# A change to a kernel

A Trainium2 kernel in raw Bass. Each change is traced through the code before it is run; then its result is given, and at the end why.

## The inputs

From the reference program:

~~~python
D_MODEL = 2048
BATCH = 1
SEQ = 512
DEPTH = 1
CHUNK = 64
WINDOW = 128
WIN_CHUNKS = WINDOW // CHUNK
HEAD_DIM = 64
ATTN_WIDTH = D_MODEL // 2
N_Q_HEADS = ATTN_WIDTH // HEAD_DIM
N_KV_HEADS = 2
Q_PER_KV = N_Q_HEADS // N_KV_HEADS
KV_WIDTH = N_KV_HEADS * HEAD_DIM
POOL_WIDTH = D_MODEL - ATTN_WIDTH
POOL_WINDOWS = (2, 4, 8, 16)
N_POOL_GROUPS = len(POOL_WINDOWS)
POOL_GROUP = POOL_WIDTH // N_POOL_GROUPS
MIX_WIDTH = ATTN_WIDTH + POOL_WIDTH
MIX_IN = ATTN_WIDTH + 2 * KV_WIDTH + POOL_WIDTH
N_MEM = 256
X_HEADS = 4
X_HEAD_DIM = 128
X_WIDTH = X_HEADS * X_HEAD_DIM
N_GROUPS = 4
EXPERTS_PER_GROUP = 8
N_EXPERTS = N_GROUPS * EXPERTS_PER_GROUP
TOP_K = 2
D_FF_EXPERT = D_MODEL // 4
MOE_BLOCK = 128
EPS = 1e-6
NEG_INF = -1e30
kernel_name = "hybrid_swa_pool_memxattn_hmoe"
_drawn_inputs = setup_inputs
def setup_inputs(seed: int = 0) -> dict:
    key = jax.random.key(seed)
    ks = jax.random.split(key, 25)
    f32 = jnp.float32
    nrm = lambda k, shape, scale: jax.random.normal(k, shape, f32) * scale
    gain = lambda k, shape: 1.0 + 0.02 * jax.random.normal(k, shape, f32)
    L = DEPTH
    return {
        "x": nrm(ks[0], (BATCH, SEQ, D_MODEL), 1.0),
        "mem": nrm(ks[1], (BATCH, N_MEM, D_MODEL), 1.0),
        "mix_norm_g": gain(ks[2], (L, D_MODEL)),
        "w_in": nrm(ks[3], (L, D_MODEL, MIX_IN), D_MODEL ** -0.5),
        "q_norm_g": gain(ks[4], (L, HEAD_DIM)),
        "k_norm_g": gain(ks[5], (L, HEAD_DIM)),
        "sink_logits": nrm(ks[6], (L, N_Q_HEADS), 0.5),
        "pool_w": nrm(ks[7], (L, N_POOL_GROUPS, POOL_GROUP, POOL_GROUP), POOL_GROUP ** -0.5),
        "pool_scale": gain(ks[8], (L, POOL_WIDTH)),
        "w_out": nrm(ks[9], (L, MIX_WIDTH, D_MODEL), MIX_WIDTH ** -0.5),
        "xattn_norm_g": gain(ks[10], (L, D_MODEL)),
        "mem_norm_g": gain(ks[11], (L, D_MODEL)),
        "xq_w": nrm(ks[12], (L, D_MODEL, X_WIDTH), D_MODEL ** -0.5),
        "xkv_w": nrm(ks[13], (L, D_MODEL, 2 * X_WIDTH), D_MODEL ** -0.5),
        "xq_norm_g": gain(ks[14], (L, X_HEAD_DIM)),
        "xk_norm_g": gain(ks[15], (L, X_HEAD_DIM)),
        "xo_w": nrm(ks[16], (L, X_WIDTH, D_MODEL), X_WIDTH ** -0.5),
        "ffn_norm_g": gain(ks[17], (L, D_MODEL)),
        "router_group_w": nrm(ks[18], (L, D_MODEL, N_GROUPS), D_MODEL ** -0.5),
        "router_group_b": nrm(ks[19], (L, N_GROUPS), 0.01),
        "router_expert_w": nrm(ks[20], (L, N_GROUPS, D_MODEL, EXPERTS_PER_GROUP), D_MODEL ** -0.5),
        "router_expert_b": nrm(ks[21], (L, N_GROUPS, EXPERTS_PER_GROUP), 0.01),
        "expert_w_gate": nrm(ks[22], (L, N_EXPERTS, D_MODEL, D_FF_EXPERT), D_MODEL ** -0.5),
        "expert_w_up": nrm(ks[23], (L, N_EXPERTS, D_MODEL, D_FF_EXPERT), D_MODEL ** -0.5),
        "expert_w_down": nrm(ks[24], (L, N_EXPERTS, D_FF_EXPERT, D_MODEL), D_FF_EXPERT ** -0.5),
    }
def setup_inputs(seed=0):
    import zlib
    import numpy as np
    out = dict(_drawn_inputs(seed))
    spreads = {}
    factors = {'mix_norm_g': 2.712,
     'q_norm_g': 6.319,
     'k_norm_g': 8.0,
     'sink_logits': 3.421,
     'xattn_norm_g': 8.0,
     'mem_norm_g': 5.878,
     'xq_norm_g': 5.533,
     'xk_norm_g': 8.0,
     'router_group_b': 32.384,
     'router_expert_b': 47.192,
     'ffn_norm_g': 8.0}
    for name, (base, spread) in spreads.items():
        noise = np.random.default_rng([zlib.crc32(name.encode()), seed]).standard_normal(out[name].shape)
        drawn = base * np.exp(spread * noise) if base else spread * noise
        out[name] = jnp.asarray(drawn.astype(out[name].dtype))
    for name, factor in factors.items():
        out[name] = (out[name] * factor).astype(out[name].dtype)
    return out
~~~

## The kernel

This version passes the check below. Parts that the changes do not touch are left out, as marked.

~~~python
from contextlib import ExitStack
import concourse.bass as bass
from concourse import mybir
P = 128
F32 = mybir.dt.float32
I32 = mybir.dt.int32
F32R = mybir.dt.float32r
ALU = mybir.AluOpType
ACT = mybir.ActivationFunctionType
AX = mybir.AxisListType.X
ds = bass.ds
D = 2048
S = 512
NT = S // P
KD = D // P
# ... lines 16 to 20 left out
NCT = 18
# ... lines 22 to 27 left out
NE = NG * EPG
FF = 512
KF = FF // P
EPS = 1e-6
NEG = -1e30
SLOTS = 64
MORE = -(-S // SLOTS) - 1
NOVER = 2 * ((2 * S // (SLOTS + 1) + 1) // 2)
NBLK = NE + NOVER
TCOL = NBLK + 2
ABSENT = 1024
ROUND = 1.5 * 2.0 ** 29
CHK = 2048
TURN_BANKS = (2, 3, 6, 7)
POOL_BANKS = (4, 6, 7)
SCORE_BANKS = (0, 2, 1, 3)
LAST_BANKS = (6, 2, 6, 2, 4, 6, 2, 4)
NSLOT = 12
# ... lines 46 to 56 stand in the diff
        def sem(name):
            return ctx.enter_context(nc.semaphore(name))
        with ExitStack() as shared:
            shared.enter_context(nc.sbuf_tensor("slots_0_1", [P, 2 * CHK], F32))
            in_hi = shared.enter_context(nc.sbuf_tensor("w_in_high", [P, 2, KD // 2, P], F32R))
            in_lo = shared.enter_context(nc.sbuf_tensor("w_in_low", [P, 2, KD // 2, P], F32R))
            att_lo = shared.enter_context(nc.sbuf_tensor("attention_low", [P, KD // 2, S], F32R))
            w_hi = shared.enter_context(nc.sbuf_tensor("weight_high", [P, 4, 2, 512], F32R))
            w_lo = shared.enter_context(nc.sbuf_tensor("weight_low", [P, 4, 2, 512], F32R))
            top = shared.enter_context(nc.sbuf_tensor("slots_10_11", [P, 2, CHK], F32R))
        with ExitStack() as shared:
            shared.enter_context(nc.sbuf_tensor("slots_0_to_3", [P, 4 * CHK], F32))
# ... lines 69 to 73 left out
        ring = sb("weight_ring", [P, NSLOT * CHK])
# ... lines 75 to 77 left out
        with nc.sbuf_tensor("mix_high", [P, KD, S], F32R) as mix_hi:
# ... lines 79 to 82 left out
        H = sb("transposed_acts", [P, KD, S])
        with ExitStack() as shared:
# ... lines 85 to 87 left out
            spread = shared.enter_context(nc.sbuf_tensor("spread", [P, S], F32R))
            shared.enter_context(nc.sbuf_tensor("ramp_of_tokens", [P, S], F32))
            last_spread = shared.enter_context(nc.sbuf_tensor("last_spread", [P, S], F32R))
        with nc.sbuf_tensor("pool_low", [P, KD // 2, S], F32R) as pool_lo:
            pass
        PB = sb("proj_buffer", [P, NCT * S])
# ... lines 94 to 123 left out
        def slot(s):
            return ring[:, s * CHK:(s + 1) * CHK]
        hs = PB[:, 0:2 * D].rearrange("p (b d) -> p b d", b=2)
        proj = PB[:, :].rearrange("p (c s) -> p c s", s=S)
        qx = PB[:, 4096:6144].rearrange("p (h s) -> p h s", s=S)
        SX = PB[:, 6144:8192].rearrange("p (b n) -> p b n", b=2)
        wr = PB[:, 8192:8192 + KD * NCOL].rearrange("p (k c) -> p k c", c=NCOL)
        tri = PB[:, 8768:8896]
        tokf = PB[:, 8960:8960 + TCOL]
        gate = PB[:, 9024:9024 + TCOL]
        meta = PB[0:1, 9088:9088 + NOVER + 1].bitcast(I32)
        first_row = PB[0:1, 8768:8768 + 2 * SLOTS].bitcast(I32)
        ids = PB[0:NBLK, 9112:9112 + SLOTS].bitcast(I32)
        tramp = PB[:, 6656:7168]
        L = vx[:, :, :].rearrange("p m n -> p (m n)")[:, 512:512 + NT * (NG + 1) * EPG].rearrange("p (t c) -> p t c", t=NT)
        LT = [vx[:, 1, 256 + j * P:256 + (j + 1) * P] for j in range(2)]
        guT = ps[:, 1, :].rearrange("p (f n) -> p f n", n=P)
        whole = PB[:, 4096:5120].rearrange("p (b n) -> p b n", b=2)
        unused = PB[:, 5120:7168]
        vB = PB[:, 4096:5120].rearrange("p (e t c) -> p e t c", e=2, t=NT)
# ... lines 144 to 149 stand in the diff
        gu = PB[:, 8192:8192 + FF]
        last_act_t = PB[:, 8704:8704 + KF * SLOTS]
        scr = ring[:, NA * CHK:NSLOT * CHK]
        memx = scr[:, 0:4096].rearrange("p (t d) -> p t d", t=2)
        memT = scr[:, 4096:8192].rearrange("p (k m) -> p k m", m=NM)
        mem_hi = pool_lo[:, :, :].rearrange("p k s -> p (k s)").rearrange("p (k m) -> p k m", m=NM)
        mem_lo = w_hi[:, :, :, :].rearrange("p r k n -> p (r k n)").rearrange("p (k m) -> p k m", m=NM)
        kv_hi = [att_lo[:, :, :].rearrange("p k s -> p (k s)")[:, j * CHK:(j + 1) * CHK].rearrange("p (k n) -> p k n", n=XW)
                 for j in range(2)]
        kv_lo = [v_.rearrange("p (k n) -> p k n", n=XW) for v_ in
                 (w_lo[:, :, :, :].rearrange("p r k n -> p (r k n)")[:, CHK:2 * CHK], top[:, 0, :], top[:, 1, :])]
# ... lines 161 to 174 left out
        a_raw = scr[:, 12288:16384].rearrange("p (k s) -> p k s", s=S)
        dist = PB[:, 5120:5120 + WIN]
        mask = PB[:, 5376:5376 + WIN]
        def quarter(n, first, last):
            return ring[:, (4 + 2 * n) * CHK + first:(4 + 2 * n) * CHK + last]
# ... lines 180 to 182 left out
        junk = quarter(3, 3584, 4096)
        G_MIX, G_XAT, G_MEM, G_FFN = 0, KD, 2 * KD, 3 * KD
        G_POOL = 4 * KD
        G_Q, G_K, G_XQ, G_XK = (G_POOL + POOLT + j for j in range(4))
# ... lines 187 to 192 stand in the diff
        gain_in = sem("gain_in")
        small_in = sem("small_in")
        consts = sem("consts")
        eps_set = sem("eps_set")
# ... lines 197 to 205 left out
        h_turned = sem("h_turned")
# ... lines 207 to 298 left out
        ids_ready = sem("ids_ready")
        first_rows = [sem("first_block_rows"), sem("second_block_rows")]
        block_rows = sem("block_rows")
        ids_stored = sem("ids_stored")
        pair_ids_in = sem("pair_ids_in")
# ... lines 304 to 329 left out
        for half in range(2):
# ... lines 331 to 343 left out
        for n in range(4):
            for at, c in enumerate(OUT_ORDER):
                early.append(((at + 1) % 4, w_out_v[:, 4 * c:4 * c + 4, n * 512:(n + 1) * 512], 512))
# ... lines 347 to 349 left out
        SEQ_XO = len(early)
        UE = SEQ_XO - 1
        loads_before = []
        for n, (s, _, _) in enumerate(early):
            loads_before.append(sum(1 for m in range(n) if early[m][0] == s))
        before_xo = [sum(1 for e in early if e[0] == s) for s in range(NSLOT)]
        early_loads = [n + (s in (4, 6, 8, 10)) for s, n in enumerate(before_xo)]
        def wait_past(eng, semaphore, value):
            if not isinstance(value, int) or value > 0:
# ... lines 359 to 361 left out
        def chunk_landed(eng, n):
            eng.wait_ge(landed[early[n][0]], 16 * (loads_before[n] + 1))
        def xo_landed(eng, n):
            eng.wait_ge(landed[4 + 2 * n], 16 * early_loads[4 + 2 * n])
        rq = {}
        def carve(spec):
            at = 4096
            for name, shape in spec:
# ... lines 370 to 372 left out
                v = PB[:, at:at + n]
                if len(shape) == 2:
                    v = v.rearrange("p (a b) -> p a b", b=shape[1])
                elif len(shape) == 3:
                    v = v.rearrange("p (a b c) -> p a b c", b=shape[1], c=shape[2])
                rq[name] = v
                at += n
            assert at <= 8192, at
        carve([("m1", (NT, NG + 1)), ("m2", (NT, NG + 1)), ("cand", (NT * (NG + 1), EPG)), ("ti", (NT, NG + 1)),
# ... lines 382 to 385 left out
               ("inside", (NT, NE)), ("beyond", (NT, NE)), ("place", (NT, NE)), ("sel", (2, NT, NE)), ("at", (2, NT)),
# ... lines 387 to 395 left out
        def expert_unit(e, u):
            if u < 4:
                return (gate_v, up_v)[u % 2][ds(e, 1), :, u // 2, :].rearrange("e p m -> p (e m)")
            return down_v[ds(e, 1), :, u - 4, :].rearrange("e p m -> p (e m)")
        LAST_UNITS = [(e, u) for e in (NE - 2, NE - 1) for u in range(4)]
        LAST_UNITS += [(e, 4 + half) for half in range(2) for e in (NE - 2, NE - 1)]
        last_down_v = expert_w_down[0].rearrange("e (p f) n -> e p f n", f=KF)
        def part_of(i):
            return i % NT, i // NT
        def unit_slot(u):
            return (4, 0, 2, 6, 8, 10)[u]
        def unit(u):
            return ring[:, unit_slot(u) * CHK:(unit_slot(u) + 2) * CHK]
        grow = PB[0:NGR, 8192:8192 + P]
        @block.sync
        def _(sp):
            for t in range(2):
                sp.dma_start(memx[:, t, :], mem[0, t * P:(t + 1) * P, :]).then_inc(mem_in[t], 16)
            for r0, v in ((G_FFN, ffn_norm_g), (G_POOL, pool_scale)):
                sp.dma_start(grow[r0:r0 + v.shape[1] // P, :], v[0].rearrange("(k p) -> k p", p=P)).then_inc(gain_in, 16)
            for r0, v in ((G_Q, q_norm_g), (G_K, k_norm_g)):
                sp.dma_start(grow[r0:r0 + 1, 0:P].rearrange("a (c n) -> a c n", c=2),
                             v[0:1, :].unsqueeze(1).broadcast_to([1, 2, HD])).then_inc(gain_in, 16)
            sp.wait_ge(gain_in, 16 * 9)
            for n, (s, src, width) in enumerate(early):
                for t in {2: (0, 1), 3: (2,), 4: (3,)}.get(n, ()):
                    sp.dma_start(X[:, t, :], x[0, t * P:(t + 1) * P, :]).then_inc(x_in[t], 16)
                if n == SEQ_OUT + 1:
                    sp.wait_ge(halves_used, HALVES_IN)
                if n == SEQ_OUT + 3:
                    for t in range(NT):
                        sp.dma_start(X[:, t, :], x[0, t * P:(t + 1) * P, :]).then_inc(x_again, 16)
                last = [m for m in range(n) if early[m][0] == s]
                if last:
                    sp.wait_ge(used, last[-1] + 1)
                sp.dma_start(slot(s).rearrange("p (k n) -> p k n", n=width), src).then_inc(landed[s], 16)
            sp.wait_ge(halves_used, HALVES_IN + 32)
            for n in range(4):
                sp.dma_start(xo_raw[n], xo_v[:, :, n * 512:(n + 1) * 512]).then_inc(landed[4 + 2 * n], 16)
            for u in (1, 2, 0, 3, 4, 5):
                if u == 1:
                    sp.wait_ge(used, SEQ_XQ + 2)
                if u == 2:
                    sp.wait_ge(xq_done, NT)
                if u in (0, 3, 4, 5):
                    quarters_done = (0, 3, 4, 5).index(u) + 1
                    sp.wait_ge(o_done, 24 + quarters_done)
# ... lines 443 to 448 stand in the diff
                n = buf.shape[1]
                sp.dma_start(buf, expert_unit(0, 3)[:, at:at + n]).then_inc(first_up_in, 16)
                at += n
            def load_units(e, b, which):
                for u in which:
                    sp.wait_ge(used, b * 6 + (UE - 6 + u + 1))
# ... lines 455 to 471 stand in the diff
                    s = unit_slot(k % 6)
                    sp.wait_ge(used, (NE - 2) * 6 + (UE - 6 + k + 1))
                    if u >= 4:
                        rows = KF if k < 11 else 2
                        cols = unit(k % 6).rearrange("p (f n) -> p f n", n=1024)
                        of_half = slice((u - 4) * 1024, (u - 3) * 1024)
                        sp.dma_start(cols[:, 0:rows, :], last_down_v[e, :, 0:rows, of_half]).then_inc(landed[s], 16)
                        if k == 11:
                            sp.dma_start(cols[:, 2:KF, :], last_down_v[e, :, 2:KF, of_half]).then_inc(last_rows_in, 16)
                    elif k not in (6, 7):
                        sp.dma_start(unit(k % 6), expert_unit(e, u)).then_inc(landed[s], 16)
                    elif k == 7:
                        for piece in range(2):
                            for side in range(2):
                                part = slice(piece * CHK, (piece + 1) * CHK)
                                sp.dma_start(unit(side)[:, part], expert_unit(e, 2 + side)[:, part]
                                             ).then_inc(landed[unit_slot(side)] if piece == 0 else last_pieces_in[side], 16)
            with sp.If(more > 0):
                with sp.Fori(NE - 2, NE) as b:
                    load_expert(b, b)
                with sp.Fori(0, NOVER) as j:
                    e = sp.value_load(meta[0:1, ds(j, 1)], min_val=0, max_val=NE - 1)
                    load_expert(e, j + NE)
            for i in range(2 * NT):
                t, side = part_of(i)
                sp.wait_ge(sum_ready, i + 1)
                sp.dma_start(out[0, t * P:(t + 1) * P, side * 1024:(side + 1) * 1024],
                             X[:, t, side * 1024:(side + 1) * 1024]).then_inc(stored, 16)
            sp.wait_ge(stored, 16 * 2 * NT)
        @block.gpsimd
        def _(pool):
# ... lines 503 to 530 left out
            for i in range(6):
                part = (slice(4 * (i // 2) + 4, 4 * (i // 2) + 8), slice(i % 2 * P, (i % 2 + 1) * P))
# ... lines 533 to 542 left out
            pool.wait_ge(used, 8)
# ... lines 544 to 556 left out
            for h in range(NH):
                slope = 2.0 ** (-8.0 * (head_at(h) + 1) / NH)
                for at, n, col in WINDOW[h % 2]:
                    part = bias[:, h, at:at + n]
# ... lines 561 to 592 left out
            pool.wait_ge(used, SEQ_POOL + 1)
            link(g.memset(tri, 1.0))
            g.affine_select(out=tri, in_=tri, compare_op=ALU.is_gt, fill=0.0, base=0,
                            pattern=[[1, P]], channel_multiplier=-1).then_inc(tri_ready, 1)
            for grp in range(NG):
                pool.dma_start(wr[:, :, grp * EPG:(grp + 1) * EPG],
                               router_expert_w[0, grp].rearrange("(p k) e -> p k e", k=KD)).then_inc(router_in, 16)
# ... lines 600 to 633 stand in the diff
            with pool.If(more > 0):
                with pool.Fori(NE // 2, NBLK // 2) as it:
                    pair_columns(it)
        @block.scalar
        def _(act):
# ... lines 639 to 669 left out
            def memory_high(b, t):
                act.wait_ge(hT_ready, 4 * t + b + 1)
                part = (slice(4 * b, 4 * b + 4), slice(t * P, (t + 1) * P))
                a.activation(mem_hi[:, part[0], part[1]], memT[:, part[0], part[1]], ACT.Copy).then_inc(mem_hi_ready, 1)
            def kv_high(j):
                n = KV_CUT[j]
                chunk_landed(act, n)
                if j < 2:
                    act.wait_ge(h_turned, 8)
                else:
                    act.wait_ge(used, KV_CUT[j - 2] + 1)
# ... lines 681 to 692 left out
            def tile_high(v, half):
                s = v // 2 % 2
                if half == 0:
                    act.wait_ge(landed[s], 16 * (loads_before[SEQ_K + v // 2] + 1))
# ... lines 697 to 716 left out
            act.wait_ge(used, 4)
# ... lines 718 to 730 left out
            act.wait_ge(used, 4)
# ... lines 732 to 746 left out
            act.wait_ge(used, 8)
# ... lines 748 to 761 left out
            a.activation(vTp[:, CHUNK:CHUNK + S], ps[:, 5, :], ACT.Copy).then_inc(v_copied, 1)
# ... lines 763 to 794 left out
            def pool_high(m):
                if m < 7:
                    act.wait_ge(pool_done, m + 1)
                else:
                    act.wait_ge(used, SEQ_POOL + 1)
# ... lines 800 to 877 left out
            def scaled_rows(t):
                act.wait_ge(rstd_done, 10 + t + 1)
                if t < 2:
                    act.wait_ge(h_turned, 40)
                else:
                    act.wait_ge(h_turned, 4 * (t + 9))
# ... lines 884 to 928 left out
            def gate_act(b, units=4):
                act.wait_ge(used, b * 6 + (UE + units))
                a.activation(gu.rearrange("q (f p) -> q f p", p=P), ps[:, 0, :].rearrange("q (p f) -> q f p", f=KF),
# ... lines 932 to 936 left out
            def down_act(b, par, high=y_hi, units=6):
                act.wait_ge(used, b * 6 + (UE + units))
                for side in range(2):
                    rows = slice(side * SLOTS, (side + 1) * SLOTS)
                    a.activation(high[par * SLOTS:(par + 1) * SLOTS, 2 * side:2 * side + 2, :], ps[rows, 4:6, :], ACT.Copy,
                                 scale=gate[rows, ds(b, 1)]).then_inc(y_act, 1)
            def block_act(b, par):
                gate_act(b)
                down_act(b, par)
# ... lines 946 to 955 stand in the diff
            block_act(0, 0)
            block_act(1, 1)
            more = act.value_load(meta[0:1, NOVER:NOVER + 1], min_val=0, max_val=NOVER)
            with act.Fori(1, NE // 2 - 1) as it:
                b = it * 2
                block_act(b, 0)
                block_act(b + 1, 1)
            with act.If(more < 1):
                gate_act(NE - 2)
                gate_act(NE - 1, units=2)
                for d, (e, u) in enumerate(LAST_UNITS[8:]):
                    par, half = e - (NE - 2), u - 4
                    act.wait_ge(last_down, d + 1)
                    for side in range(2):
                        rows = slice(side * SLOTS, (side + 1) * SLOTS)
                        a.activation(last_hi[par * SLOTS:(par + 1) * SLOTS, 2 * half + side, :], ps[rows, 4 * (1 - par) + half, :],
                                     ACT.Copy, scale=gate[rows, e:e + 1]).then_inc(y_act, 1)
            with act.If(more > 0):
                with act.Fori(NE // 2 - 1, NBLK // 2) as it:
                    b = it * 2
# ... lines 976 to 978 left out
        def _(dve):
# ... lines 980 to 995 left out
            def turned(T, dstT, at, gcol):
                for b in range(4):
                    dve.wait_ge(h_turned, T * 4 + b + 1)
                    v.tensor_tensor(dstT[:, 4 * b:4 * b + 4, at:at + P],
# ... lines 1000 to 1006 left out
            for t in range(2):
                for b in range(4):
                    if t == 0 and b == 1:
                        scale_front(1, memx[:, 1, :])
                    dve.wait_ge(h_turned, t * 4 + b + 1)
# ... lines 1012 to 1015 left out
            def kv_low(j):
                n = KV_CUT[j]
                for half in range(2):
                    dve.wait_ge(kv_hi_ready, 2 * j + half + 1)
                    part = slice(2 * half, 2 * half + 2)
                    v.tensor_tensor(kv_lo[n % 3][:, part, :], chunk(n, XW)[:, part, :], kv_hi[j % 2][:, part, :].bitcast(F32),
                                    ALU.subtract).then_inc(kv_lo_ready, 1)
            def rows_turned(t, first=0, last=4):
                for b in range(first, last):
                    i = 4 * t + b
                    dve.wait_ge(h_turned, (t + 2) * 4 + b + 1)
# ... lines 1027 to 1074 left out
            def normed_keys():
# ... lines 1076 to 1087 left out
                for g in range(2):
                    v.tensor_copy(kdup[(1 - g) * HD:(2 - g) * HD, g, CHUNK:CHUNK + S],
                                  kdup[g * HD:(g + 1) * HD, g, CHUNK:CHUNK + S]).then_inc(k_ready, 1)
# ... lines 1091 to 1214 left out
            def scale_rows(t):
# ... lines 1216 to 1220 left out
                if t >= 2:
                    dve.wait_ge(h_turned, 4 * T - 4)
# ... lines 1223 to 1271 left out
            def router_turned(t, part):
                for m in part:
                    b = (m + 2) % 4
                    dve.wait_ge(h_turned, (10 + t) * 4 + m + 1)
# ... lines 1276 to 1391 left out
            v.tensor_scalar(first_row, ps[0:1, 4, 0:2 * SLOTS], float(ABSENT), float(S - 1), ALU.add, ALU.min).then_inc(first_ids, 1)
# ... lines 1393 to 1396 left out
            link(v.tensor_reduce(r["at"], r["sel"], AX, ALU.add))
            link(v.tensor_scalar(r["bkn"], r["at"], -(SLOTS / 2 - 0.5), ROUND, ALU.add, ALU.add))
            link(v.tensor_scalar(r["bk"], r["bkn"], -ROUND, None, ALU.add))
            link(v.tensor_tensor(r["row"], r["at"], r["bk"], ALU.subtract))
# ... lines 1401 to 1409 left out
            link(v.reciprocal(r["gg"], r["gsum"]))
            dve.wait_ge(texp_done, 1)
            link(v.tensor_scalar(r["w"][:, 1], r["et"], 1.0, None, ALU.add))
            dve.wait_ge(tokens_done, 1)
# ... lines 1414 to 1419 stand in the diff
            v.tensor_tensor(r["Bw"], r["one"], wide(r["w"].rearrange("p k t -> p (k t)").unsqueeze(2), P, 2 * NT, TCOL),
                            ALU.mult).then_inc(gates_onehot, 1)
            link(v.tensor_tensor(r["ec"], wide(r["upto"].unsqueeze(1), P, NOVER, NE),
                                 wide(io64[:, 0:NOVER].unsqueeze(2), P, NOVER, NE), ALU.is_le))
# ... lines 1424 to 1430 left out
            def add_part_of(i, bank, done, signal):
                t, side = part_of(i)
                dve.wait_ge(part_done, done)
# ... lines 1434 to 1443 left out
            def y_rest(b, par, side, high, low):
                rows = slice(side * SLOTS, (side + 1) * SLOTS)
                dve.wait_ge(y_act, b * 2 + (side + 1))
                v.scalar_tensor_tensor(out=low[par * SLOTS:(par + 1) * SLOTS, 2 * side:2 * side + 2, :], in0=ps[rows, 4:6, :],
                                       scalar=gate[rows, ds(b, 1)],
                                       in1=high[par * SLOTS:(par + 1) * SLOTS, 2 * side:2 * side + 2, :].bitcast(F32),
                                       op0=ALU.mult, op1=ALU.subtract).then_inc(y_dve, 1)
            def block_dve(b, par, pair):
                if par == 0 and pair is not None:
                    add_parts(pair * 8 - 8, 0)
                gated(b)
                if par == 0 and pair is not None:
                    add_parts(pair * 8 - 8, 1)
                if par == 1:
                    v.tensor_scalar(spread[:, :], tramp, tokf[:, ds(b - 1, 1)], None, ALU.is_equal).then_inc(spread_ready, 1)
                for side in range(2):
                    y_rest(b, par, side, y_hi, y_lo)
            def last_blocks():
# ... lines 1462 to 1470 left out
                gated(b + 1, last_act_t)
                part_before(7)
                def last_rest(d):
                    e, u = LAST_UNITS[8 + d]
                    par, half = e - (NE - 2), u - 4
                    mine = slice(par * SLOTS, (par + 1) * SLOTS)
                    for side in range(2):
                        rows = slice(side * SLOTS, (side + 1) * SLOTS)
                        dve.wait_ge(y_act, 2 * NE - 4 + 2 * d + side + 1)
                        v.scalar_tensor_tensor(out=last_lo[mine, 2 * half + side, :], in0=ps[rows, 4 * (1 - par) + half, :],
# ... lines 1481 to 1496 left out
            more = dve.value_load(meta[0:1, NOVER:NOVER + 1], min_val=0, max_val=NOVER)
            with dve.Fori(1, NE // 2 - 1) as it:
                b = it * 2
                block_dve(b, 0, it)
                block_dve(b + 1, 1, it)
            with dve.If(more < 1):
                last_blocks()
            with dve.If(more > 0):
                with dve.Fori(NE // 2 - 1, NBLK // 2) as it:
                    b = it * 2
                    block_dve(b, 0, it)
                    block_dve(b + 1, 1, it)
                for half in range(2):
                    add_parts(4 * NBLK - 8, half, last=True)
        @block.tensor
        def _(pe):
            mm, turn = nc.tensor.matmul, nc.tensor.transpose
            def keep_busy(n):
                for _ in range(n):
# ... lines 1516 to 1519 left out
            turn(ps[:, 7, 0:NGR], PB[0:NGR, 8192:8192 + P], ident[0:NGR, 0:NGR]).then_inc(gain_turned, 1)
            def turn_tile(T, rows, first):
                pe.wait_ge(front_scaled, T + 1)
                for b in range(4):
# ... lines 1524 to 1527 left out
                    ins.then_inc(h_turned, 1)
            def memory_keys(c):
# ... lines 1530 to 1549 left out
                ins.then_inc(used, 1)
            def memory_values(c):
# ... lines 1552 to 1566 left out
                ins.then_inc(used, 1)
# ... lines 1568 to 1590 left out
            def col_tile(n, bank, between=None, at=3):
                for half in range(2):
                    pe.wait_ge(w_hi_ready, n * 2 + (half + 1))
                    pe.wait_ge(w_lo_ready, n * 2 + (half + 1))
                    for kk in range(KD // 2):
                        k = half * (KD // 2) + kk
                        high_k = mix_hi[:, k, :].rearrange("p (t n) -> p t n", n=P)
                        for part, (w_, h_) in enumerate(((in_hi, high_k), (in_hi, h_lo[:, :, k, :]), (in_lo, high_k))):
                            ins = mm(ps[:, bank, :].rearrange("p (t n) -> p t n", n=P), w_[:, half, kk, :], h_, start=(k == 0 and part == 0),
                                     stop=(k == KD - 1 and part == 2))
                            if half == 1 and kk == 0 and part == 0:
                                ins.then_inc(used, 1)
# ... lines 1603 to 1685 left out
            for m in range(8):
# ... lines 1687 to 1694 left out
                ins.then_inc(pool_done if m < 7 else used, 1)
# ... lines 1696 to 1700 left out
            def out_products(n, t, u):
# ... lines 1702 to 1705 left out
                for kk in range(2):
# ... lines 1707 to 1710 left out
                    for part, (m_, w_) in enumerate(((high_k, w_hi), (high_k, w_lo), (low, w_hi))):
                        ins = mm(ps[:, 4 * (n % 2) + t, :], m_, w_[:, r, kk, :],
                                 start=(u % 8 == 0 and kk == 0 and part == 0), stop=(u % 8 == 7 and kk == 1 and part == 2))
                        if half == 1 and t == 0 and kk == 0 and part == 0:
                            ins.then_inc(used, 1)
                return ins
            def turn_scaled(t):
                T = 6 + t
                pe.wait_ge(rows_scaled, t + 1)
                for b in range(4):
# ... lines 1721 to 1723 left out
                    ins.then_inc(h_turned, 1)
# ... lines 1725 to 1747 left out
            def queries(t):
# ... lines 1749 to 1751 left out
                for c in range(4):
# ... lines 1753 to 1762 left out
                    if t == NT - 1 and c < 3:
                        ins.then_inc(used, 1)
# ... lines 1765 to 1805 left out
            def cross_out(t):
                pe.wait_ge(oT_ready, t + 1)
                for n in range(4):
# ... lines 1809 to 1818 left out
                    ins = mm(ps[:, n % 2, :], H[:, CUT, part], xo_raw[n][:, CUT, :], start=False, stop=True)
                    ins.then_inc(o_done, 1)
            def turn_router(t, summed, part):
                pe.wait_ge(qx_ready, XH)
                pe.wait_ge(oT_ready, min(summed + 1, NT))
                for m in part:
# ... lines 1825 to 1831 left out
                    ins.then_inc(h_turned, 1)
            def logits(t, part):
# ... lines 1834 to 1836 left out
                for m in part:
                    b = (m + 2) % 4
                    pe.wait_ge(hT_ready, (10 + t) * 4 + m + 1)
                    for j in range(4):
                        k, side = 4 * b + j, j % 2
                        ins = mm(ps[side * SLOTS:side * SLOTS + NCOL, 5, t * P:(t + 1) * P], wr[:, k, :], H[:, k, t * P:(t + 1) * P],
# ... lines 1843 to 1916 left out
            pe.wait_ge(gates_onehot, 1)
            for n in range(2 * NT):
                ins = mm(ps[0:SLOTS, 5, 0:TCOL], P_r[:, n, :].bitcast(F32), rq["Bw"][:, n, :], start=(n == 0),
                         stop=(n == 2 * NT - 1))
# ... lines 1921 to 1927 stand in the diff
                    if u == 3:
                        loads -= 1
                    if u < 2 and not (isinstance(b, int) and b < 1):
# ... lines 1931 to 1936 stand in the diff
                return unit(u).rearrange("p (k n) -> p k n", n=FF)[:, kk, :]
            def spread_matmuls(i, bank, onehot, high, low, start=True, stop=True):
                t, side = part_of(i)
                for y in (high, low):
                    for n in range(2):
                        ins = mm(ps[:, bank + n, :], onehot[:, t * P:(t + 1) * P], y[:, 2 * side + n, :],
                                 start=(start and y is high), stop=(stop and y is low))
# ... lines 1944 to 1952 left out
            def last_pair(blocks):
                pe.wait_ge(y_dve, 2 * blocks)
                pe.wait_ge(spread_ready, blocks // 2)
                for half in range(2):
# ... lines 1957 to 1963 stand in the diff
                for c in range(2):
                    if c == 1 and between is not None:
                        between()
                    for kk in range(8):
                        k = 8 * c + kk
                        for side in range(2):
                            e, u = b, 2 * c + side
                            if place is not None:
# ... lines 1972 to 1976 left out
                            ins = mm(ps[side * SLOTS:(side + 1) * SLOTS, 0, :], xsT[:, k, par * SLOTS:(par + 1) * SLOTS],
                                     gate_up_weights(e, u, kk), start=(k == 0), stop=(k == KD - 1), skip_group_check=True)
                            if isinstance(b, int) and b == 0 and c == 0 and kk == 3:
                                ins.then_inc(first_used, 1)
                            if kk == 7:
                                ins.then_inc(used, 1)
            def turn_gu(b):
                pe.wait_ge(gu_copied, b + 1)
                for f in range(KF):
                    ins = turn(guT[:, f, :], gu[:, f * P:(f + 1) * P], ident[:, :])
                ins.then_inc(gu_turned, 1)
            def down(b, place=None):
                pe.wait_ge(act_ready, b + 1)
                wait_past(pe, y_dve, b * 2)
                for f in range(KF):
                    e, u = b, 4 + f // 2
                    if place is not None:
# ... lines 1994 to 1996 left out
                    w = unit(u)[:, f % 2 * D:(f % 2 + 1) * D]
                    for n in (0, 2, 1, 3):
                        half = slice(n // 2 * SLOTS, (n // 2 + 1) * SLOTS)
                        ins = mm(ps[half, 4 + n % 2, :], act_t[:, f * SLOTS:(f + 1) * SLOTS],
                                 w[:, n * 512:(n + 1) * 512], start=(f == 0), stop=(f == KF - 1), skip_group_check=True)
                    if f % 2 == 1:
                        ins.then_inc(used, 1)
            def block_pe(b, par, pair):
                gate_up(b, par)
                if par == 1:
                    turn_gu(b)
                    if pair is not None:
                        pe.wait_ge(part_added, pair * 8)
                behind = par == 0 and pair is not None
# ... lines 2011 to 2014 left out
                if par == 0:
# ... lines 2016 to 2019 left out
            def last_blocks():
# ... lines 2021 to 2041 left out
                def last_down_of(d):
                    e, u = LAST_UNITS[8 + d]
                    par, half = e - (NE - 2), u - 4
                    at = (8 + d) % 6
                    x = (act_t, last_act_t)[par]
                    for f in range(KF):
                        if f == 0:
                            expert_landed(NE - 1, at)
                        if d == 3 and f == 2:
                            pe.wait_ge(last_rows_in, 16)
                        w = unit(at)[:, f * 1024:(f + 1) * 1024]
                        for side in range(2):
                            ins = mm(ps[side * SLOTS:(side + 1) * SLOTS, 4 * (1 - par) + half, :], x[:, f * SLOTS:(f + 1) * SLOTS],
                                     w[:, side * 512:(side + 1) * 512], start=(f == 0), stop=(f == KF - 1),
                                     skip_group_check=True)
                    ins.then_inc(last_down, 1)
                def last_part(i):
                    freed = {2: 1, 3: 2, 5: 3, 6: 4, 7: 5}.get(i)
                    if freed is not None:
# ... lines 2061 to 2120 left out
~~~

## The check

Each version is built for the chip and then run in the instruction-level simulator with its race detector on. The run must end, and the outputs must be finite and agree with the reference within bounds. A version can fail by a data race, a semaphore race, a deadlock, NaN or inf, wrong values, a read of memory that it has not written, or a refusal by the build. The simulator fills memory that was never written with NaN and refuses most reads of bytes that still belong to an earlier tile.

## Change 1, to the kernel above

~~~diff
--- before.py
+++ after.py
@@ -46,11 +46,12 @@
 NA = 4
 NCOL = NG + NE
 CUT = 3
+BY_ACT, BY_DVE = 24, 14
 def hybrid_block(nc, x, mem, mix_norm_g, w_in, q_norm_g, k_norm_g, sink_logits, pool_w, pool_scale,
                  w_out, xattn_norm_g, mem_norm_g, xq_w, xkv_w, xq_norm_g, xk_norm_g, xo_w, ffn_norm_g,
                  router_group_w, router_group_b, router_expert_w, router_expert_b,
                  expert_w_gate, expert_w_up, expert_w_down, out):
-    ids_dram = nc.dram_tensor("block_ids", (NBLK // 2, 2 * SLOTS), I32, kind="Internal").ap()
+    ids_dram = nc.dram_tensor("block_ids", (NBLK // 2 + 1, 2 * SLOTS), I32, kind="Internal").ap()
     with ExitStack() as ctx:
         def sb(name, shape, dt=F32):
             return ctx.enter_context(nc.sbuf_tensor(name, shape, dt))
@@ -144,6 +145,7 @@
         spare = PB[:, 4096:6144].rearrange("p (t n) -> p t n", n=512)
         Hf = H[:, :, :].rearrange("p k s -> p (k s)")
         xsT = PB[:, 0:KD * P].rearrange("p (k n) -> p k n", n=P)
+        second_gate = PB[:, 2048:4096]
         first_up = [PB[:, 4096:6144], kx[:, :, :].rearrange("p h n -> p (h n)"), vx[:, :, :].rearrange("p m n -> p (m n)")]
         act_t = PB[:, 7680:7680 + KF * SLOTS]
         sil = PB[:, 7936:7936 + KF * SLOTS]
@@ -187,6 +189,7 @@
         landed = [sem(f"landed{s}") for s in range(NSLOT)]
         used = sem("chunks_used")
         first_up_in = sem("first_up_in")
+        second_gate_in = sem("second_gate_in")
         first_used = sem("first_halves_used")
         mem_in = [sem("mem_in0"), sem("mem_in1")]
         x_in = [sem(f"x_in{t}") for t in range(NT)]
@@ -443,6 +446,8 @@
                 if u == 5:
                     sp.wait_ge(parts_done, 32)
                 sp.dma_start(unit(u), expert_unit(1 if u == 3 else 0, u)).then_inc(landed[unit_slot(u)], 16)
+            sp.wait_ge(h_turned, 56)
+            sp.dma_start(second_gate, expert_unit(1, 0)[:, 0:CHK]).then_inc(second_gate_in, 16)
             sp.wait_ge(table_ready, 1)
             at = 0
             for buf in first_up:
@@ -455,17 +460,21 @@
                     sp.dma_start(unit(u), expert_unit(e, u)).then_inc(landed[unit_slot(u)], 16)
             def load_expert(e, b):
                 load_units(e, b, range(6))
-            for half in range(2):
-                for u in range(2):
-                    if half == 0:
-                        sp.wait_ge(first_used, u + 1)
-                    else:
-                        sp.wait_ge(used, UE + u + 1)
-                    sp.dma_start(unit(u)[:, half * CHK:(half + 1) * CHK], expert_unit(1, u)[:, half * CHK:(half + 1) * CHK]
-                                 ).then_inc(landed[unit_slot(u)], 16)
+            def load_half(e, u, half):
+                part = slice(half * CHK, (half + 1) * CHK)
+                sp.dma_start(unit(u)[:, part], expert_unit(e, u)[:, part]).then_inc(landed[unit_slot(u)], 16)
+            sp.wait_ge(first_used, 2)
+            load_half(1, 1, 0)
+            for u in range(2):
+                sp.wait_ge(used, UE + u + 1)
+                load_half(1, u, 1)
             load_units(1, 1, (2, 4, 5))
+            load_half(2, 0, 0)
+            sp.wait_ge(used, 2 * 6 + (UE - 6 + 1))
+            load_half(2, 0, 1)
+            load_units(2, 2, range(1, 6))
             more = sp.value_load(meta[0:1, NOVER:NOVER + 1], min_val=0, max_val=NOVER)
-            with sp.Fori(2, NE - 2) as b:
+            with sp.Fori(3, NE - 2) as b:
                 load_expert(b, b)
             with sp.If(more < 1):
                 for k, (e, u) in enumerate(LAST_UNITS):
@@ -600,34 +609,38 @@
             pool.dma_start(wr[:, :, NE:NCOL], router_group_w[0].rearrange("(p k) e -> p k e", k=KD)).then_inc(router_in, 16)
             pool.wait_ge(xo_part, NT)
             g.memset(L[:, :, :], NEG).then_inc(logits_padded, 1)
-            def copy_columns(tokens, par, first, done, free=None):
+            def copy_columns(tokens, par, first, done, free=None, loaded=None):
                 for at in range(first, SLOTS, 32):
+                    n = min(32, SLOTS - at)
                     _, where = nc.values_load_multi_w_load_instructions(
-                        tokens[:, at:at + 32], engines=(mybir.EngineType.Pool,), min_val=0, max_val=S - 1)
-                    if at == 0:
+                        tokens[:, at:at + n], engines=(mybir.EngineType.Pool,), min_val=0, max_val=S - 1)
+                    if at == 0 and free is not None:
                         pool.wait_ge(gu_copied, free)
-                    for j in range(32):
+                    if at + n == SLOTS and loaded is not None:
+                        loaded()
+                    for j in range(n):
                         ins = g.tensor_copy(xsT[:, :, par * SLOTS + at + j], H[:, :, ds(where[j], 1)].rearrange("p k n -> p (k n)"))
                 ins.then_inc(done, 1)
             pool.wait_ge(first_ids, 1)
             pool.wait_ge(h_turned, 56)
-            for par in range(2):
-                copy_columns(first_row[0:1, par * SLOTS:(par + 1) * SLOTS], par, 32, first_rows[par])
+            copy_columns(first_row[0:1, 0:SLOTS], 0, BY_ACT + BY_DVE, first_rows[0])
+            pool.wait_ge(ids_ready, 1)
+            pool.dma_start(ids_dram[0:NBLK // 2, :].rearrange("j (e s) -> (j e) s", e=2), ids[:, :]).then_inc(ids_stored, 16)
+            copy_columns(first_row[0:1, SLOTS:2 * SLOTS], 1, 28, first_rows[1])
             pool.wait_ge(table_ready, 1)
             g.iota(tramp, pattern=[[1, S]], base=0, channel_multiplier=0,
                    allow_small_or_imprecise_dtypes=True).then_inc(tramp_ready, 1)
-            pool.wait_ge(ids_ready, 1)
-            pool.dma_start(ids_dram.rearrange("j (e s) -> (j e) s", e=2), ids[:, :]).then_inc(ids_stored, 16)
             pool.wait_ge(first_rows[1], 2)
             pool.wait_ge(ids_stored, 16)
-            def block_columns(b, par):
-                copy_columns(first_row[0:1, par * SLOTS:(par + 1) * SLOTS], par, 0, block_rows, free=pool.to_reg(b - 1))
+            def load_ids(it):
+                pool.dma_start(first_row[0:1, :], ids_dram[ds(it, 1), :]).then_inc(pair_ids_in, 16)
             def pair_columns(it):
-                pool.dma_start(first_row[0:1, :], ids_dram[ds(it, 1), :]).then_inc(pair_ids_in, 16)
                 landed_ids = pool.to_reg(it * 16)
                 pool.wait_ge(pair_ids_in, landed_ids)
-                block_columns(it * 2, 0)
-                block_columns(it * 2 + 1, 1)
+                for par in range(2):
+                    copy_columns(first_row[0:1, par * SLOTS:(par + 1) * SLOTS], par, 0, block_rows,
+                                 free=pool.to_reg(it * 2 + par - 1), loaded=(lambda: load_ids(it + 1)) if par else None)
+            load_ids(1)
             with pool.Fori(1, NE // 2) as it:
                 pair_columns(it)
             more = pool.value_load(meta[0:1, NOVER:NOVER + 1], min_val=0, max_val=NOVER)
@@ -946,10 +959,10 @@
             act.wait_ge(first_ids, 1)
             act.wait_ge(h_turned, 56)
             act.wait_ge(hT_ready, 56)
-            for par in range(2):
+            for par, n in enumerate((BY_ACT, 28)):
                 _, where = nc.values_load_multi_w_load_instructions(
-                    first_row[0:1, par * SLOTS:par * SLOTS + 32], engines=(mybir.EngineType.Activation,), min_val=0, max_val=S - 1)
-                for j in range(32):
+                    first_row[0:1, par * SLOTS:par * SLOTS + n], engines=(mybir.EngineType.Activation,), min_val=0, max_val=S - 1)
+                for j in range(n):
                     ins = a.activation(xsT[:, :, par * SLOTS + j], H[:, :, ds(where[j], 1)].rearrange("p k n -> p (k n)"), ACT.Copy)
                 ins.then_inc(first_rows[par], 1)
             act.wait_ge(table_ready, 1)
@@ -1414,6 +1427,12 @@
             link(v.tensor_scalar(tokf[0:SLOTS, :], ps[0:SLOTS, 4, 0:TCOL], float(ABSENT), None, ALU.add))
             link(v.tensor_scalar(tokf[SLOTS:P, 0:TCOL - 1], ps[0:SLOTS, 4, 1:TCOL], float(ABSENT), None, ALU.add))
             v.tensor_scalar(ids[:, :], ps[0:NBLK, 6, 0:SLOTS], float(ABSENT), float(S - 1), ALU.add, ALU.min).then_inc(ids_ready, 1)
+            dve.wait_ge(h_turned, 56)
+            _, where = nc.values_load_multi_w_load_instructions(
+                first_row[0:1, BY_ACT:BY_ACT + BY_DVE], engines=(mybir.EngineType.DVE,), min_val=0, max_val=S - 1)
+            for j in range(BY_DVE):
+                ins = v.tensor_copy(xsT[:, :, BY_ACT + j], H[:, :, ds(where[j], 1)].rearrange("p k n -> p (k n)"))
+            ins.then_inc(first_rows[0], 1)
             link(v.reciprocal(r["w"][:, 1], r["w"][:, 1]))
             link(v.tensor_tensor(r["w"][:, 0], r["gg"], r["w"][:, 1], ALU.mult))
             link(v.tensor_tensor(r["w"][:, 1], r["w"][:, 0], r["et"], ALU.mult))
@@ -1921,7 +1940,10 @@
             ins.then_inc(gates_done, 1)
             def expert_landed(b, u):
                 s = unit_slot(u)
-                if isinstance(b, int) and b == 0 and u == 3:
+                if isinstance(b, int) and b == 1 and u == 0:
+                    pe.wait_ge(second_gate_in, 16)
+                    pe.wait_ge(landed[s], 16 * (early_loads[s] + 2))
+                elif isinstance(b, int) and b == 0 and u == 3:
                     pe.wait_ge(first_up_in, 16 * 3)
                 else:
                     loads = 1
@@ -1931,6 +1953,8 @@
                         loads += 1
                     pe.wait_ge(landed[s], b * 16 + 16 * (early_loads[s] + loads))
             def gate_up_weights(b, u, kk):
+                if isinstance(b, int) and b == 1 and u == 0 and kk < 4:
+                    return second_gate.rearrange("p (k n) -> p k n", n=FF)[:, kk, :]
                 if isinstance(b, int) and b == 0 and u == 3:
                     part = first_up[0 if kk < 4 else kk // 2 - 1].rearrange("p (k n) -> p k n", n=FF)
                     return part[:, kk if kk < 4 else kk % 2, :]
@@ -1957,7 +1981,7 @@
                     spread_parts(0, half, last=True)
             def gate_up(b, par, place=None, between=None):
                 if isinstance(b, int) and b < 2:
-                    pe.wait_ge(first_rows[b], 2)
+                    pe.wait_ge(first_rows[b], 3 - b)
                 else:
                     pe.wait_ge(block_rows, b - 1)
                 wait_past(pe, gu_copied, b)
~~~

### Trace

1. The diff, hunk by hunk.
 - Constants: `BY_ACT, BY_DVE = 24, 14`. `ids_dram` gains one row.
 - `second_gate = PB[:, 2048:4096]` and semaphore `second_gate_in`.
 - SP loads the first half of expert 1's unit 0 into `second_gate` after `h_turned` 56.
 - SP's startup loads are rewritten: (1,1,0), (1,0,1), (1,1,1), units 2, 4, 5 of block 1, (2,0,0), (2,0,1), units 1 to 5 of block 2. The Fori starts at 3.
 - Pool: uneven column shares, an earlier id store, and id loads one pair ahead into `first_row`.
 - ACT copies 24 and 28 columns. DVE copies 14.
 - PE: block 1 unit 0 waits on `second_gate_in` and `landed[4]`. `gate_up_weights` reads `second_gate` for kk < 4. `first_rows` is waited to `3 - b`.

2. Column counts. Block 0: ACT 0..23, DVE 24..37, Pool from 38 with n = min(32, 26) = 26, so 64 in all. Its three increments meet `3 - 0`. Block 1: ACT 28, Pool 28..59 and 60..63, with one `then_inc` after the loop, so two increments meet `3 - 1`. These close.

3. Are DVE's copies legal and fed? `tensor_copy` takes SBUF to SBUF, [128, 16], all from partition 0. H columns are complete: `first_ids` follows the logits, whose matmuls wait for `hT_ready`. The xsT bytes 0:2048 lie under `hs`, whose last PE reads give `h_turned` 56, which DVE waits for.

4. Does DVE's read of `first_row[24:38]` precede `load_ids(1)`? Pool waits for `first_rows[1]` 2, which covers ACT and Pool, and earlier for `table_ready`. The lines incrementing `table_ready` are left out. SP uses it to overwrite PB from 4096, the `rq` work area, which suggests it comes after DVE's table work. No finding is rested on this.

5. Is `second_gate` free and written before use? It lies in the second row block of `hs`, finished at `h_turned` 56. xsT ends at 2048 and the `rq` area starts at 4096. The 4 x 512 columns of `expert_unit(1, 0)[:, 0:CHK]` match kk 0..3. PE waits for 16. Closed.

6. `landed[4]` counts (`unit_slot(0)` = 4). With E = `early_loads[4]`: block 0 brings E+1, (1,0,1) brings E+2, (2,0,0) E+3, (2,0,1) E+4. PE at block 1 waits for 16(E+2). At block 2 the general formula gives 32 + 16(E+2) = 16(E+4). At block 3 it is E+5, matched by the Fori's first load. For slot 0, block 1 waits for E0+3 after block 0 and two halves. The totals agree.

7. Can 16(E+2) be reached by something other than (1,0,1)? SP issues (1,0,1) after `used >= UE + 1`. It goes on to (1,1,1) and then `load_units(1, 1, (2, 4, 5))`, whose waits are `used` >= UE+3, UE+5, UE+6. These are all block 0's increments: four from gate_up, two from `down(0)`. Then `load_half(2, 0, 0)` is issued with no further wait and increments the same `landed[4]`. Block 1's unit 0 first increments `used` at UE+7, which SP awaits only before `load_half(2, 0, 1)`.

8. So nothing makes SP wait for (1,0,1) to land, nor for PE to pass its 16(E+2) wait, before (2,0,0) is issued. PE may still be standing at that wait when `used` is UE+6. With both in flight, 16 increments beyond E+1 can be a mixture: some engines' second +1 from (2,0,0) and a missing one from (1,0,1). The Trainium skill's DMA page says that two DMAs in flight sharing one semaphore can satisfy a wait early, and that completion is not FIFO per issuing engine.

9. Does another line order them? The loads of units 2, 4, 5 use other slots' semaphores and SP does not wait for them. The old code issued block 2's unit 0 only after `used >= UE + 7`, past PE's wait, and its two halves for block 1 were waited for together. Removing that wait for (2,0,0) is what exposes the semaphore. Elsewhere split loads get their own semaphore: `last_rows_in`, `last_pieces_in`. The data bytes of (2,0,0) themselves are safe: block 0's reads of the first half are over and block 1 reads `second_gate`. The fault is in the count.

10. Pool's prefetch. In pair `it`, the load of `it + 1` is issued after both 32-id groups of par 1 are in registers, and the next pair waits for `it * 16`. One load is in flight at a time, so the values and counts hold. Row 16 at it = 15 is written: NOVER = 16, NBLK = 48, 24 rows. Row 24 is loaded only at it = 23 in the overflow loop, is never written, and its contents are never used.

11. What lies under the prefetch at it = 15? `first_row` is PB[0, 8768:8896]. `last_act_t` is PB[:, 8704:8960], which covers it. With `more < 1`, no engine waits for the 15th completed prefetch (`load_ids(16)`) before `last_act_t` is written: Pool's section ends after the If. DVE's `gated(b + 1, last_act_t)` for block 31 depends on Pool's later column copies, and so on the issue of that DMA, not on its landing. Before the change each id load was awaited at once. So the DMA write and DVE's write, or PE's reads of `last_act_t`, are unordered: a second fault, later in the run and only on the path without overflow.

12. Deadlock check. Pool's `ids_ready` wait before its second copy needs DVE, and DVE's new wait is for PE's `h_turned` 56. SP's wait for `first_used` 2 needs `first_rows[0]` 3, from three engines that do not wait for SP there. No cycle appears in the printed lines.

13. Weighing. The `landed[4]` wait at block 1 is met first, on every input, and two DMAs' increments can satisfy it. The `last_act_t` overlap follows at the end of the loop as a data race. The expected first failure is the semaphore race; a detector taking same-queue completions as ordered would reach the data race instead. A pass is unlikely.

Verdict before the run: it fails with a semaphore race (chance of passing: 8 in 100).

### Result

The version failed with a semaphore race.

~~~text
SemaphoreRace: SP (I-191) increments semaphore 104:landed4 from 48 to 64 and is not ordered after PE (I-11607)'s wait for it >= 48, which can be met by SP (I-182) (incremented it to 48) and also by this update: on hardware the wait may pass after either.
~~~

## Trying a fix

Steps 7 and 8 found it: I-191, `load_half(2, 0, 0)`, lifts `landed4` to 64 unordered with PE's wait for 48, meant for I-182, `load_half(1, 0, 1)`. Moving the latter onto `second_gate_in` separates them. Step 11's `load_ids(16)` also needs a DVE wait before `last_act_t`.

~~~diff
--- before.py
+++ after.py
@@ -461,12 +461,13 @@
             def load_expert(e, b):
                 load_units(e, b, range(6))
-            def load_half(e, u, half):
+            def load_half(e, u, half, done=None):
                 part = slice(half * CHK, (half + 1) * CHK)
-                sp.dma_start(unit(u)[:, part], expert_unit(e, u)[:, part]).then_inc(landed[unit_slot(u)], 16)
+                sp.dma_start(unit(u)[:, part], expert_unit(e, u)[:, part]
+                             ).then_inc(landed[unit_slot(u)] if done is None else done, 16)
             sp.wait_ge(first_used, 2)
             load_half(1, 1, 0)
             for u in range(2):
                 sp.wait_ge(used, UE + u + 1)
-                load_half(1, u, 1)
+                load_half(1, u, 1, second_gate_in if u == 0 else None)
             load_units(1, 1, (2, 4, 5))
             load_half(2, 0, 0)
@@ -1520,4 +1521,5 @@
                 block_dve(b + 1, 1, it)
             with dve.If(more < 1):
+                dve.wait_ge(pair_ids_in, 16 * (NE // 2))
                 last_blocks()
             with dve.If(more > 0):
@@ -1942,6 +1944,5 @@
                 s = unit_slot(u)
                 if isinstance(b, int) and b == 1 and u == 0:
-                    pe.wait_ge(second_gate_in, 16)
-                    pe.wait_ge(landed[s], 16 * (early_loads[s] + 2))
+                    pe.wait_ge(second_gate_in, 32)
                 elif isinstance(b, int) and b == 0 and u == 3:
                     pe.wait_ge(first_up_in, 16 * 3)
@@ -1950,5 +1951,5 @@
                     if u == 3:
                         loads -= 1
-                    if u < 2 and not (isinstance(b, int) and b < 1):
+                    if u == 1 and not (isinstance(b, int) and b < 1):
                         loads += 1
                     pe.wait_ge(landed[s], b * 16 + 16 * (early_loads[s] + loads))
~~~

PE now waits for both loads on `second_gate_in`, 32 in all. `landed[4]` holds E+1 after block 0 and E+3 for block 2, which `loads` of 1 gives; slot 0 keeps its counts. The 16 id loads make 256, and the last needs only `gu_copied` of earlier blocks, so DVE's wait should not deadlock. A left-out direct wait on `landed[4]`, or another hidden race around `first_row`, is the remaining risk. Chance of passing: 77 in 100.

The patched version passed the check.

The message is gone and no other followed, which confirms the semaphore cure in the simulator; the patched version was not run on a chip. The early load of block 2's half is kept. DVE's wait on `pair_ids_in` was not tested alone, so step 11's fault is neither shown nor excluded. "Needs only `gu_copied`" is short: Pool also waits for `pair_ids_in` 240. The lines that raise `gu_copied` are left out.

## Why change 1 failed

The rule, from the message: an increment of a shared semaphore must be ordered after any wait that it could also satisfy, or after the increments which that wait counts.

Before the change, block 2's unit 0 was loaded whole, and only once `used` had reached UE+7. Block 1's unit 0 gives that increment, so PE had passed its wait.

A chip could be harmed: the Trainium skill's DMA page says two DMAs sharing a semaphore can fill a count early, so PE could read a half that has not fully landed. Not run on a chip.

The trace in hindsight. Steps 7 and 8 decided it. The recounts of columns, `landed[4]`, `landed[0]` and id rows hold. In step 3, 0:2048 are fp32 columns of `PB`, not bytes.

Step 9 is false where it says "Elsewhere split loads get their own semaphore": both halves of (1, 1) increment `landed[0]`, awaited together as 16(E0+3).

The result settles that PE's wait is unordered with that load; the order of `block_pe` around it is left out. Step 4 rested on left-out lines for `table_ready`, and step 5 partly on unprinted turns.

The overlap of step 11, the prefetch landing in `last_act_t`, was not reported by any run; the patched version puts a wait on DVE before it. Step 11's "15th" leaves out `load_ids(1)`, issued ahead of the loop: `load_ids(16)` is the sixteenth id load, and the fifteenth is awaited at it = 15.

To carry over. When a load is issued earlier than before, check whether its increment on a shared semaphore can meet a wait that an earlier load should satisfy, by finding a signal that proves either that the waiter has passed or that the loads which the wait counts have landed. If there is neither, give one of the two loads another semaphore.
